# A change to a kernel

A Trainium2 kernel in Tile for eight cores. Each change is traced through the code before it is run; then its result is given, and at the end why.

## The inputs

From the reference program:

~~~python
D_MODEL = 1024
BATCH = 1
SEQ = 1024
DEPTH = 1
D_MIX = D_MODEL
SB_HEADS = 8
HEAD_DIM = 64
SB_WIDTH = SB_HEADS * HEAD_DIM
CONV_GROUPS = 8
CONV_WIDTH = D_MIX - SB_WIDTH
CONV_K = 3
SB_BLOCK = 128
N_KEYS = 128
N_EXPERTS = N_KEYS * N_KEYS
PEER_HEADS = 8
PEER_DK = 256
D_HALF = PEER_DK // 2
PEER_TOPK = 16
PEER_CHUNK = 128
EPS = 1e-6
kernel_name = "hymba_sb_conv_peer_block"
_drawn_inputs = setup_float32
def setup_float32(seed: int = 0) -> dict:
    key = jax.random.key(0)
    ks = jax.random.split(key, 14)
    f32 = jnp.float32
    nrm = lambda k, shape, s: jax.random.normal(k, shape, f32) * s
    gain = lambda k, shape: 1.0 + 0.02 * jax.random.normal(k, shape, f32)
    return {
        "x": jax.random.normal(ks[0], (BATCH, SEQ, D_MODEL), f32),
        "mix_norm_g": gain(ks[1], (DEPTH, D_MODEL)),
        "w_in": nrm(ks[2], (DEPTH, D_MODEL, 3 * SB_WIDTH + 3 * CONV_WIDTH), D_MODEL ** -0.5),
        "conv_w": nrm(ks[3], (DEPTH, CONV_K, CONV_WIDTH), 0.5),
        "conv_b": nrm(ks[4], (DEPTH, CONV_WIDTH), 0.02),
        "attn_out_g": gain(ks[5], (DEPTH, SB_WIDTH)),
        "conv_out_g": gain(ks[6], (DEPTH, CONV_WIDTH)),
        "w_out": nrm(ks[7], (DEPTH, D_MIX, D_MODEL), D_MIX ** -0.5),
        "ffn_norm_g": gain(ks[8], (DEPTH, D_MODEL)),
        "peer_wq": nrm(ks[9], (DEPTH, D_MODEL, PEER_HEADS * PEER_DK), D_MODEL ** -0.5),
        "peer_keys": nrm(ks[10], (DEPTH, 2, PEER_HEADS, N_KEYS, D_HALF), D_HALF ** -0.5),
        "peer_u": nrm(ks[11], (DEPTH, N_EXPERTS, D_MODEL), D_MODEL ** -0.5),
        "peer_v": nrm(ks[12], (DEPTH, N_EXPERTS, D_MODEL), 0.5),
        "final_norm_g": gain(ks[13], (D_MODEL,)),
    }
def setup_float32(seed=0):
    import zlib
    import numpy as np
    out = dict(_drawn_inputs(seed))
    spreads = {}
    factors = {}
    for name, (base, spread) in spreads.items():
        noise = np.random.default_rng([zlib.crc32(name.encode()), seed]).standard_normal(out[name].shape)
        drawn = base * np.exp(spread * noise) if base else spread * noise
        out[name] = __import__('jax').numpy.asarray(drawn.astype(out[name].dtype))
    for name, factor in factors.items():
        out[name] = (out[name] * factor).astype(out[name].dtype)
    return out
def setup_inputs():
    return {k: jnp.asarray(v).astype(jnp.bfloat16) for k, v in setup_float32(0).items()}
~~~

## The kernel

This version passes the check below.

~~~python
import concourse.bass as bass
from concourse import mybir
from concourse.kernels.custom_comms.mesh import tile_mesh_reducescatter_device
ACT = mybir.ActivationFunctionType
OP = mybir.AluOpType
BF = mybir.dt.bfloat16
F32 = mybir.dt.float32
I32 = mybir.dt.int32
AX = mybir.AxisListType
GROUPS = [list(range(8))]
def input_shard_spec():
    return {
        "peer_u": (None, ("core_a", "core_b", "hbm"), None),
        "peer_v": (None, ("core_a", "core_b", "hbm"), None),
    }
def kernel(tc, ins, outs):
    nc = tc.nc
    x_d = ins["x"][0]
    w_in_d = ins["w_in"][0]
    w_out_d = ins["w_out"][0]
    wq_d = ins["peer_wq"][0]
    keys_d = ins["peer_keys"][0]
    u_d = ins["peer_u"][0]
    v_d = ins["peer_v"][0]
    out_d = outs[0][0]
    pid = nc.sync.partition_id()
    def exchange(out_ap, in_ap, stream=None, **pat):
        with tc.collective(replica_groups=GROUPS, shared_outs=[out_ap], sems=1, stream=stream) as cc:
            (recv,) = cc.sems
            inc = cc.remote_dma_broadcast_einops(out_ap, in_ap, remote_sem=recv, **pat)
            cc.wait_inc(recv, inc, acquire=[out_ap])
    pers_cm = tc.sbuf_pool(name="pers", bufs=1)
    pers = pers_cm.__enter__()
    ps_cm = tc.psum_pool(name="psum", bufs=1)
    ps = ps_cm.__enter__()
    def mm_tile(shape=(128, 512), dt=F32):
        return ps.tile(list(shape), dt, name="mm", tag="mm", bufs=3)
    def ut_tile(shape=(128, 8, 128), dt=BF):
        return ps.tile(list(shape), dt, name="ut", tag="ut", bufs=2)
    def av_tile(shape=(128, 512), dt=F32):
        return ps.tile(list(shape), dt, name="av", tag="av", bufs=1)
    def w_tile(shape=(128, 512), dt=F32):
        return ps.tile(list(shape), dt, name="wps", tag="wps", bufs=2)
    def after(inst, target):
        tc.add_manual_dep(inst.ins, target.ins.name, mybir.DependencyInfo(mybir.DependencyClass.Sync, mybir.DependencyReason.DATA), reason="order")
    ut_cm = tc.sbuf_pool(name="utp", bufs=1, side="right")
    utp = ut_cm.__enter__()
    wsrc = pers.tile([128, 512], BF, name="wsrc")
    nc.vector.memset(wsrc[:], 0.0)
    negones = pers.tile([128, 128], BF, name="negones")
    nc.vector.memset(negones[:], -1.0)
    df = pers.tile([128, 128], F32, name="df")
    di = ii = pers.tile([128, 128], I32, name="ii")
    nc.gpsimd.iota(di[:], [[1, 128]], base=0, channel_multiplier=-1)
    nc.vector.tensor_copy(df[:], di[:])
    ident = pers.tile([128, 128], BF, name="ident")
    nc.vector.tensor_single_scalar(ident[:], df[:], 0.0, op=OP.is_equal)
    mhalf = pers.tile([128, 1], F32, name="mhalf")
    nc.vector.memset(mhalf[:], -0.5)
    nc.gpsimd.iota(ii[:], [[1, 128]], base=0, channel_multiplier=0)
    cmask = pers.tile([128, 128], BF, name="cmask")
    negL = pers.tile([128, 128], BF, name="negL")
    half2 = pers.tile([128, 2], BF, name="half2")
    pair = pers.tile([128, 128], F32, name="pair")
    identf = pers.tile([128, 128], F32, name="identf")
    iot = pers.tile([128, 128, 16], BF, name="iot")
    def consts_attention():
        nc.vector.tensor_single_scalar(cmask[:], df[:], 0.0, op=OP.is_gt)
        nc.vector.tensor_scalar(negL[:], df[:], 0.0, -1.0, op0=OP.is_le, op1=OP.mult)
        nc.vector.memset(half2[:], 0.0)
        nc.vector.memset(half2[0:64, 0:1], 1.0)
        nc.vector.memset(half2[64:128, 1:2], 1.0)
    def consts_late(tmp):
        iob = tmp.tile([128, 128], BF, name="iob")
        nc.vector.tensor_copy(iob[:], ii[:])
        nc.vector.tensor_copy(iot[:], iob[:].unsqueeze(2).to_broadcast([128, 128, 16]))
        nc.vector.memset(eps[:], 1e-6)
        pai = tmp.tile([128, 64], I32, name="pai")
        nc.gpsimd.iota(pai[:], [[0, 64]], base=0, channel_multiplier=1)
        nc.vector.tensor_scalar(pai[:], pai[:], 15, 2, op0=OP.bitwise_and, op1=OP.logical_shift_left)
        paf = tmp.tile([128, 64], F32, name="paf")
        iaf = tmp.tile([128, 64], F32, name="iaf")
        nc.vector.tensor_copy(paf[:], pai[:])
        nc.vector.tensor_copy(iaf[:], ii[:, 0:64])
        nc.vector.tensor_tensor(out=paf[:], in0=iaf[:], in1=paf[:], op=OP.subtract)
        for dq in range(4):
            nc.vector.tensor_single_scalar(sel[:, dq, :], paf[:], float(dq), op=OP.is_equal)
        pmi = tmp.tile([64, 64], I32, name="pmi")
        nc.gpsimd.iota(pmi[:], [[0, 64]], base=0, channel_multiplier=1)
        nc.vector.tensor_single_scalar(pmi[:], pmi[:], 2, op=OP.logical_shift_right)
        pmf = tmp.tile([64, 64], F32, name="pmf")
        nc.vector.tensor_copy(pmf[:], pmi[:])
        iof = tmp.tile([64, 64], F32, name="iof")
        nc.vector.tensor_single_scalar(pmi[:], ii[0:64, 0:64], 2, op=OP.logical_shift_right)
        nc.vector.tensor_copy(iof[:], pmi[:])
        nc.vector.tensor_tensor(out=pair4[:], in0=iof[:], in1=pmf[:], op=OP.is_equal)
    def spread_gain(tmp):
        s4i = tmp.tile([4, 64], I32, name="s4i")
        nc.vector.tensor_single_scalar(s4i[:], ii[0:4, 0:64], 3, op=OP.bitwise_and)
        s4f = tmp.tile([4, 64], F32, name="s4f")
        nc.vector.tensor_copy(s4f[:], s4i[:])
        sel4 = tmp.tile([4, 64], BF, name="sel4")
        nc.vector.tensor_scalar(sel4[:], s4f[:], df[0:4, 0:1], 0.0, op0=OP.add, op1=OP.is_equal)
        fgp = w_tile([64, 256])
        nc.tensor.matmul(fgp[:], lhsT=sel4[:], rhs=fraw[:], start=True, stop=True)
        nc.vector.tensor_copy(fg[:], fgp[:])
    UT = utp.tile([128, 16, 8, 128], BF, name="UT")
    xn_all = [utp.tile([128, 8, 8, 64], BF, name=f"xn_all{h}") for h in range(2)]
    xnT = [pers.tile([128, 8, 64], BF, name=f"xnT{h}") for h in range(2)]
    x1 = [pers.tile([128, 512], F32, name=f"x1_{h}") for h in range(2)]
    keysT = pers.tile([128, 16, 128], BF, name="keysT")
    fg = pers.tile([64, 256], BF, name="fg")
    sel = pers.tile([128, 4, 64], BF, name="sel")
    pair4 = pers.tile([64, 64], F32, name="pair4")
    eps = pers.tile([64, 1], F32, name="eps")
    dr_cm = tc.tile_pool(name="dram", bufs=1, space=bass.MemoryType.DRAM)
    dr = dr_cm.__enter__()
    x1d = [dr.tile([64, 1024], F32, name=f"x1d{h}") for h in range(2)]
    gT = pers.tile([128, 24], F32, name="gT")
    cT = pers.tile([128, 4], F32, name="cT")
    def rstd(ms, scale, rows):
        t = pers.tile([128, ms.shape[1]], F32, name="rs_t", tag="rs_t", bufs=4)
        r = pers.tile([128, ms.shape[1]], F32, name="rs_r", tag="rs_r", bufs=4)
        nc.vector.tensor_scalar(t[:rows], ms, scale, 1e-6, op0=OP.mult, op1=OP.add)
        nc.gpsimd.tensor_tensor(out=r[:rows], in0=t[:rows], in1=mhalf[:rows].to_broadcast([rows, ms.shape[1]]), op=OP.pow)
        return r
    mid_cm = tc.sbuf_pool(name="mid", bufs=1)
    mid = mid_cm.__enter__()
    wq = [mid.tile([128, 4, 2048], BF, name=f"wq{k}", offset=16384 * k) for k in range(2)]
    wout = mid.tile([128, 8, 1024], BF, name="wout", offset=32768)
    us_cm = tc.sbuf_pool(name="ustp", bufs=1, side="right", reuse_waits="tile")
    us = us_cm.__enter__()
    fc_cm = tc.sbuf_pool(name="frontC", bufs=1)
    fc = fc_cm.__enter__()
    fa_cm = tc.sbuf_pool(name="frontA", bufs=1)
    fa = fa_cm.__enter__()
    graw = fc.tile([24, 128], BF, name="graw")
    nc.scalar.dma_start(out=graw[0:8, :], in_=ins["mix_norm_g"][0].rearrange("(r f) -> r f", r=8))
    nc.scalar.dma_start(out=graw[8:16, :], in_=ins["ffn_norm_g"][0].rearrange("(r f) -> r f", r=8))
    nc.scalar.dma_start(out=graw[16:24, 0:64], in_=ins["attn_out_g"][0].rearrange("(r f) -> r f", r=8))
    nc.scalar.dma_start(out=graw[16:24, 64:128], in_=ins["conv_out_g"][0].rearrange("(r f) -> r f", r=8))
    fraw = fc.tile([4, 256], BF, name="fraw")
    nc.scalar.dma_start(out=fraw[:], in_=ins["final_norm_g"].rearrange("(q c) -> q c", q=4))
    craw = fc.tile([4, 128], BF, name="craw")
    nc.gpsimd.memset(craw[:], 0.0)
    xt = []
    def load_x(n):
        t = mid.tile([128, 1024], BF, name=f"xt{n}", offset=2048 * n)
        nc.sync.dma_start(out=t[:], in_=x_d[n * 128:(n + 1) * 128, :])
        xt.append(t)
    wS = fa.tile([128, 8, 3, 2, 64], BF, name="wS")
    w_in_v = w_in_d.rearrange("(c p) (s f) -> p c s f", p=128, s=6)
    def load_w(s):
        nc.sync.dma_start(out=wS[:, :, s % 3, s // 3, :], in_=w_in_v[:, :, s, bass.ds(pid * 64, 64)])
    load_x(0)
    load_x(1)
    load_w(0)
    load_w(3)
    load_x(2)
    load_x(3)
    for s in (1, 4, 2, 5):
        load_w(s)
    nc.sync.dma_start(out=craw[0:3, 64:128], in_=ins["conv_w"][0][:, bass.ds(pid * 64, 64)])
    nc.sync.dma_start(out=craw[3:4, 64:128], in_=ins["conv_b"][:, bass.ds(pid * 64, 64)])
    for n in range(4, 8):
        load_x(n)
    selr = fa.tile([8, 4, 128], BF, name="selr")
    u_v = u_d.rearrange("(j e) d -> j e d", e=128)
    ust = []
    def load_u(j):
        t = us.tile([128, 1024], BF, name="ust", tag="ust", bufs=12)
        d = nc.sync.dma_start(out=t[:], in_=u_v[j])
        if j >= 6:
            after(d, sqi[0])
        ust.append(t)
    x_own = []
    for h in range(2):
        t = fc.tile([128, 512], BF, name=f"xown{h}")
        for dh in range(2):
            nc.sync.dma_start(out=t[64 * dh:64 * dh + 64, :], in_=x_d[bass.ds(pid * 64 + 512 * h, 64), dh * 512:(dh + 1) * 512])
        x_own.append(t)
    for r0 in (0, 4):
        for part in range(2):
            nc.sync.dma_start(out=wout[64 * part:64 * part + 64, r0:r0 + 4], in_=w_out_d[512 * part + 64 * r0:512 * part + 64 * r0 + 256, :].rearrange("(r p) d -> p r d", p=64))
    for j in range(6):
        load_u(j)
    kraw = us.tile([128, 16, 128], BF, name="kraw")
    wq_v = wq_d.rearrange("(c p) n -> p c n", p=128)
    def load_wq(c, target):
        after(nc.sync.dma_start(out=wq[c // 4][:, c % 4, :], in_=wq_v[:, c, :]), target)
    def load_rest():
        for j in range(6, 16):
            load_u(j)
        for two in range(2):
            nc.sync.dma_start(out=kraw[:, two::2, :], in_=keys_d[two].rearrange("h n d -> n h d"))
    def ut_group(j, eng="v"):
        tp = ut_tile()
        for c in range(8):
            nc.tensor.transpose(tp[:, c, :], ust[j][:, c * 128:(c + 1) * 128], ident[:])
        if eng == "a":
            nc.scalar.copy(UT[:, j], tp[:])
        else:
            nc.vector.tensor_copy(UT[:, j], tp[:])
    def keys_group(q):
        tp = ut_tile()
        for k in range(8):
            nc.tensor.transpose(tp[:, k, :], kraw[:, q * 8 + k, :], ident[:])
        nc.vector.tensor_copy(keysT[:, q * 8:(q + 1) * 8, :], tp[:])
    ms_cm = tc.manual_schedule(engines={mybir.EngineType.PE, mybir.EngineType.DVE, mybir.EngineType.Activation})
    ms_cm.__enter__()
    def warm(n):
        wt = av_tile()
        for k in range(n):
            nc.tensor.matmul(wt[:], lhsT=negones[:], rhs=wsrc[:], start=True, stop=True)
    def gains():
        gps = ut_tile([128, 24])
        nc.tensor.transpose(gps[:], graw[:], ident[0:24, 0:24])
        nc.vector.tensor_copy(gT[:], gps[:])
    def conv_gains():
        gps = ut_tile([128, 4])
        nc.tensor.transpose(gps[:], craw[:], ident[0:4, 0:4])
        nc.vector.tensor_copy(cT[:], gps[:])
    g_mix, g_ffn, g_out = gT[:, 0:8], gT[:, 8:16], gT[:, 16:24]
    def scale_w(g):
        for c in range(8):
            w = wS[:, c, g]
            if c >= 5:
                nc.scalar.activation(w, w, ACT.Copy, scale=g_mix[:, c:c + 1])
            else:
                nc.vector.tensor_scalar(w, w, g_mix[:, c:c + 1], None, op0=OP.mult)
    xT = mid.tile([128, 8, 1024], BF, name="xT", offset=16384)
    pj = [fc.tile([128, 1024], BF, name=f"pj{g}") for g in range(3)]
    ssq = [fa.tile([128, 4], F32, name=f"ss{th}") for th in range(2)]
    rb = [fa.tile([128, 512], F32, name=f"rb{th}") for th in range(2)]
    def xtr(n, eng="v"):
        tp = ut_tile()
        for c in range(8):
            nc.tensor.transpose(tp[:, c, :], xt[n][:, c * 128:(c + 1) * 128], ident[:])
        (nc.scalar.copy if eng == "a" else nc.vector.tensor_copy)(xT[:, :, n * 128:(n + 1) * 128], tp[:])
    def sqx(n, eng="a"):
        acc = ssq[n // 4][:, n % 4:n % 4 + 1]
        if eng == "a":
            junk = fa.tile([128, 1024], BF, name="junk", tag="junk", bufs=1)
            nc.scalar.activation(junk[:], xt[n][:], ACT.Square, accum_out=acc)
        else:
            junkv = fa.tile([128, 1024], BF, name="junkv", tag="junkv", bufs=1)
            nc.vector.tensor_tensor_reduce(out=junkv[:], in0=xt[n][:], in1=xt[n][:], scale=1.0, scalar=0.0, op0=OP.mult, op1=OP.add, accum_out=acc)
    rrow = {}
    def rows_a(th):
        rrow[th] = rstd(ssq[th][:], 1.0 / 1024, 128)
    def rows_b(th):
        r = rrow[th]
        rhl = fa.tile([128, 8], BF, name="rhl", tag="rhl", bufs=2)
        nc.vector.tensor_copy(rhl[:, 0:4], r[:])
        nc.vector.tensor_tensor(out=rhl[:, 4:8], in0=r[:], in1=rhl[:, 0:4], op=OP.subtract)
        rTp = ut_tile([8, 128])
        nc.tensor.transpose(rTp[:], rhl[:], ident[:])
        rTs = fa.tile([8, 128], BF, name="rTs", tag="rTs", bufs=2)
        nc.vector.tensor_copy(rTs[:], rTp[:])
        rrow[th] = rTs
    def rows_c(th):
        rbp = w_tile()
        for k in range(4):
            nc.tensor.matmul(rbp[:, k * 128:(k + 1) * 128], lhsT=selr[:, k, :], rhs=rrow[th][:], start=True, stop=True)
        nc.scalar.copy(rb[th][:], rbp[:])
    pps = {}
    def proj_mm(th, g, hooks={}):
        sl = slice(th * 512, (th + 1) * 512)
        p = pps[th, g] = mm_tile()
        for c in range(8):
            if c in hooks:
                hooks[c](th)
            nc.tensor.matmul(p[:], lhsT=wS[:, c, g].rearrange("p a b -> p (a b)"), rhs=xT[:, c, sl], start=(c == 0), stop=(c == 7))
    def proj_ev(th, g, part=None):
        sl = slice(th * 512, (th + 1) * 512)
        p = pps[th, g]
        if part == "q":
            nc.vector.scalar_tensor_tensor(qz[0:64, sl], p[0:64], 0.125, rb[th][0:64], op0=OP.mult, op1=OP.mult)
        elif part == "g":
            nc.vector.tensor_tensor(out=pj[0][64:128, sl], in0=p[64:128], in1=rb[th][64:128], op=OP.mult)
        else:
            nc.vector.tensor_tensor(out=pj[g][:, sl], in0=p[:], in1=rb[th][:], op=OP.mult)
    qz = fc.tile([128, 1024], BF, name="qz")
    nc.gpsimd.memset(qz[64:128, :], 0.0)
    vt = fc.tile([128, 8, 2, 64], BF, name="vt")
    def vtr(th):
        vps = ut_tile([128, 4, 64])
        for k in range(4):
            n = 4 * th + k
            nc.tensor.transpose(vps[:, k, :], pj[2][0:64, n * 128:(n + 1) * 128], ident[0:64, 0:64])
        nc.scalar.copy(vt[:, 4 * th:4 * th + 4], vps[:].unsqueeze(2).to_broadcast([128, 4, 2, 64]))
    consts_attention()
    nc.vector.tensor_single_scalar(identf[:], df[:], 0.0, op=OP.is_equal)
    nc.vector.tensor_copy(pair[:], identf[:])
    for po in (0, 64):
        nc.vector.tensor_copy(pair[po:po + 64, 64 - po:128 - po], identf[po:po + 64, po:po + 64])
    seltmp = fa.tile([8, 4], F32, name="seltmp")
    nc.vector.tensor_tensor(out=seltmp[:], in0=identf[0:8, 0:4], in1=identf[0:8, 4:8], op=OP.add)
    nc.vector.tensor_copy(selr[:], seltmp[:].unsqueeze(2).to_broadcast([8, 4, 128]))
    warm(8)
    xtr(0)
    sqx(0)
    xtr(1)
    sqx(1)
    gains()
    scale_w(0)
    warm(1)
    xtr(2)
    sqx(2)
    xtr(3)
    sqx(3)
    warm(1)
    rows_a(0)
    scale_w(1)
    fb_cm = tc.sbuf_pool(name="frontB", bufs=1)
    fb = fb_cm.__enter__()
    send = fb.tile([128, 1024], BF, name="send")
    hi = slice(64, 128)
    u = fb.tile([128, 1026], BF, name="u")
    nc.vector.memset(u[hi, 0:2], 0.0)
    dg = fb.tile([128, 3, 128], BF, name="dg")
    def conv_taps():
        conv_gains()
        for k in range(3):
            nc.vector.tensor_scalar(dg[hi, k, :], ident[hi, :], cT[hi, k:k + 1], None, op0=OP.mult)
    def conv_u(h):
        a, b = 512 * h, 512 * h + 512
        nc.vector.tensor_tensor(out=u[hi, a + 2:b + 2], in0=pj[1][hi, a:b], in1=pj[2][hi, a:b], op=OP.mult)
    def conv_y(h):
        a, b = 512 * h, 512 * h + 512
        yp = w_tile()
        for k in range(3):
            nc.tensor.matmul(yp[:], lhsT=dg[hi, k, :], rhs=u[hi, a + k:b + k], start=(k == 0), stop=(k == 2))
        nc.vector.scalar_tensor_tensor(send[hi, a:b], yp[hi], cT[hi, 3:4], pj[0][hi, a:b], op0=OP.add, op1=OP.mult)
    kT = pj[1]
    sp, S = {}, {}
    def z1(h, *js):
        for j in js:
            z_one(h, j)
    def z_one(h, j):
        nj = 4 * h + 4
        c0 = max(0, 128 * j - 512 * h)
        zp = mm_tile()
        nc.tensor.matmul(zp[:, c0:512], lhsT=kT[:, j * 128:(j + 1) * 128], rhs=qz[:, 512 * h + c0:512 * h + 512], start=True, stop=True)
        s_ = fb.tile([128, 512], BF, name="sp", tag="sp", bufs=8)
        nc.scalar.activation(s_[:, c0:512], zp[:, c0:512], ACT.Softplus)
        diag = j >= 4 * h
        if diag:
            nc.vector.tensor_tensor(out=s_[:, c0:c0 + 128], in0=s_[:, c0:c0 + 128], in1=cmask[:], op=OP.mult)
        sp[h, j] = (s_, c0, diag)
        if j == nj - 1:
            S[h, j - 1] = s_
        elif j > 0:
            prev = S[h, j]
            nxt = fb.tile([128, 512], BF, name="S", tag="S", bufs=6)
            e0 = c0
            if diag:
                e0 = c0 + 128
                nc.vector.tensor_copy(nxt[:, c0:e0], s_[:, c0:e0])
            if e0 < 512:
                nc.vector.tensor_tensor(out=nxt[:, e0:512], in0=prev[:, e0:512], in1=s_[:, e0:512], op=OP.add)
            S[h, j - 1] = nxt
    ats = {}
    def logits(h, j):
        s_, c0, diag = sp[h, j]
        lp = mm_tile()
        nc.tensor.matmul(lp[:, c0:512], lhsT=kT[:, j * 128:(j + 1) * 128], rhs=qz[:, 512 * h + c0:512 * h + 512], start=True, stop=False)
        if j < 4 * h + 3:
            c1 = sp[h, j + 1][1]
            nc.tensor.matmul(lp[:, c1:512], lhsT=negones[:], rhs=S[h, j][:, c1:512], start=False, stop=False)
        nc.tensor.matmul(lp[:, c0:512], lhsT=negL[:], rhs=s_[:, c0:512], start=False, stop=True)
        at = fb.tile([128, 512], BF, name="at", tag="at", bufs=4)
        nc.scalar.activation(at[:, c0:512], lp[:, c0:512], ACT.Exp)
        if diag:
            nc.vector.tensor_tensor(out=at[:, c0:c0 + 128], in0=at[:, c0:c0 + 128], in1=cmask[:], op=OP.min)
        ats[h, j] = at
    avp = {}
    def av(h, j):
        s_, c0, diag = sp[h, j]
        if j == 4 * h + 3:
            avp[h] = av_tile()
            nc.tensor.matmul(avp[h][:], lhsT=negones[:], rhs=wsrc[:], start=True, stop=False)
        nc.tensor.matmul(avp[h][:, c0:512], lhsT=vt[:, j].rearrange("p a b -> p (a b)"), rhs=ats[h, j][:, c0:512], start=False, stop=(j == 0))
    rvs = []
    def exch_o(h):
        nc.vector.tensor_copy(send[0:64, h * 512:(h + 1) * 512], avp[h][0:64])
        rv = fb.tile([128, 8, 64], BF, name="rv", tag="rv", bufs=1)
        exchange(rv[:], send[:, h * 512:(h + 1) * 512], rearrange="R p (S t) -> S p R t")
        rvs.append(rv)
    sqi = []
    ogs = {}
    def ogain(h):
        rv = rvs[h]
        rg = fb.tile([128, 8, 64], BF, name="rg", tag="rg", bufs=1)
        nc.vector.tensor_tensor(out=rg[:], in0=rv[:], in1=g_out.unsqueeze(2).to_broadcast([128, 8, 64]), op=OP.mult)
        sq = fb.tile([128, 8, 64], BF, name="sq", tag="sq", bufs=1)
        sqi.append(nc.vector.tensor_tensor(out=sq[:], in0=rv[:], in1=rv[:], op=OP.mult))
        ogs[h] = rg, sq
    def oproj(h):
        rg, sq = ogs[h]
        sps = ut_tile([128, 2], F32)
        wps = [w_tile() for _ in range(2)]
        for r in range(8):
            for part in range(2):
                rows_ = slice(64 * part, 64 * part + 64)
                for dh in range(2):
                    nc.tensor.matmul(wps[part][64 * dh:64 * dh + 64, :], lhsT=rg[rows_, r, :], rhs=wout[rows_, r, dh * 512:(dh + 1) * 512], start=(r == 0), stop=(r == 7))
            if r == 1:
                for dh in range(2):
                    for r2_ in range(8):
                        nc.tensor.matmul(sps[64 * dh:64 * dh + 64], lhsT=sq[:, r2_, :], rhs=half2[:], start=(r2_ == 0), stop=(r2_ == 7))
        rr = rstd(sps[:], 1.0 / 512, 128)
        acc = x1[h]
        nc.vector.scalar_tensor_tensor(acc[:], wps[0][:], rr[:, 0:1], x_own[h][:], op0=OP.mult, op1=OP.add)
        nc.vector.scalar_tensor_tensor(acc[:], wps[1][:], rr[:, 1:2], acc[:], op0=OP.mult, op1=OP.add)
        for dh in range(2):
            nc.sync.dma_start(out=x1d[h][:, dh * 512:(dh + 1) * 512], in_=acc[64 * dh:64 * dh + 64, :])
    xnf = [fb.tile([128, 512], F32, name="xnf", tag="xnf", bufs=1) for h in range(2)]
    ss2s = {}
    def fnorm_a(h):
        acc = x1[h]
        junk2 = fb.tile([128, 512], BF, name="junk2", tag="junk2", bufs=1)
        ss2 = fb.tile([128, 1], F32, name="ss2", tag="ss2", bufs=2)
        nc.scalar.activation(junk2[:], acc[:], ACT.Square, accum_out=ss2[:])
        ss2s[h] = ss2
    def fnorm(h):
        acc = x1[h]
        ss2 = ss2s[h]
        sp2 = ut_tile([128, 1], F32)
        nc.tensor.matmul(sp2[:], lhsT=pair[:], rhs=ss2[:], start=True, stop=True)
        r2 = rstd(sp2[:], 1.0 / 1024, 128)
        nc.vector.tensor_scalar(xnf[h][:], acc[:], r2[:, 0:1], None, op0=OP.mult)
    def xntr(h):
        tp = ut_tile([128, 4, 128], F32)
        for k in range(4):
            nc.tensor.transpose(tp[:, k, :], xnf[h][:, k * 128:(k + 1) * 128], identf[:])
        i = nc.vector.tensor_tensor(out=xnT[h][:].rearrange("p (dh k) t -> p k dh t", dh=2), in0=tp[:].rearrange("p k (dh t) -> p k dh t", dh=2), in1=g_ffn.rearrange("p (dh k) -> p k dh", dh=2).unsqueeze(3).to_broadcast([128, 4, 2, 64]), op=OP.mult)
        exchange(xn_all[h][:], xnT[h][:], repeat="R p c i -> S p R c i")
        return i
    proj_mm(0, 0)
    def rows_b0(th):
        rows_b(th)
        scale_w(2)
        sqx(4)
    proj_mm(0, 1, {4: rows_b0, 6: rows_c})
    proj_ev(0, 0, "q")
    proj_ev(0, 1)
    xtr(4)
    xtr(5)
    proj_ev(0, 0, "g")
    z1(0, 3, 2, 1, 0)
    logits(0, 3)
    logits(0, 2)
    proj_mm(0, 2)
    spread_gain(fa)
    sqx(5)
    sqx(6)
    conv_taps()
    proj_ev(0, 2)
    conv_u(0)
    logits(0, 1)
    logits(0, 0)
    vtr(0)
    xtr(6)
    xtr(7, "a")
    sqx(7)
    conv_y(0)
    av(0, 3)
    av(0, 2)
    av(0, 1)
    av(0, 0)
    exch_o(0)
    rows_a(1)
    proj_mm(1, 0)
    proj_mm(1, 1, {1: rows_b, 5: rows_c})
    ogain(0)
    ut_group(0)
    proj_ev(1, 0, "q")
    proj_ev(1, 1)
    oproj(0)
    load_rest()
    z1(1, 7, 6)
    ut_group(1, "a")
    proj_ev(1, 0, "g")
    z1(1, 5)
    ut_group(2)
    z1(1, 4)
    fnorm_a(0)
    proj_mm(1, 2)
    proj_ev(1, 2)
    z1(1, 3)
    fnorm(0)
    ut_group(3, "a")
    z1(1, 2)
    ut_group(4)
    z1(1, 1)
    conv_u(1)
    xn_i = xntr(0)
    for c in range(4):
        load_wq(c, xn_i)
    z1(1, 0)
    ut_group(5)
    vtr(1)
    conv_y(1)
    logits(1, 7)
    ut_group(6)
    logits(1, 6)
    ut_group(7)
    logits(1, 5)
    av(1, 7)
    av(1, 6)
    logits(1, 4)
    ut_group(8)
    av(1, 5)
    logits(1, 3)
    ut_group(9)
    av(1, 4)
    logits(1, 2)
    ut_group(10)
    av(1, 3)
    logits(1, 1)
    ut_group(11)
    av(1, 2)
    logits(1, 0)
    ut_group(12)
    av(1, 1)
    ut_group(13)
    av(1, 0)
    exch_o(1)
    ut_group(14, "a")
    ut_group(15)
    keys_group(0)
    keys_group(1)
    us_cm.__exit__(None, None, None)
    gp_cm = tc.sbuf_pool(name="gp", bufs=1, side="right", reuse_waits="tile")
    gp = gp_cm.__enter__()
    G = gp.tile([128, 16, 8, 128], BF, name="G")
    def up(h, j):
        p = mm_tile()
        for c in range(8):
            nc.tensor.matmul(p[:], lhsT=UT[:, j, c, :], rhs=xn_all[h][:, :, c, :], start=(c == 0), stop=(c == 7))
        nc.scalar.activation(G[:, j, 4 * h:4 * h + 4, :].rearrange("p q (r a) -> p r q a", r=8), p[:].rearrange("p (r q a) -> p r q a", r=8, q=4), ACT.Gelu_apprx_tanh)
    up(0, 0)
    ogain(1)
    oproj(1)
    for c in range(4, 8):
        load_wq(c, sqi[1])
    fnorm_a(1)
    up(0, 1)
    up(0, 2)
    fnorm(1)
    up(0, 3)
    xntr(1)
    consts_late(fa)
    up(0, 4)
    up(0, 5)
    fb_cm.__exit__(None, None, None)
    fa_cm.__exit__(None, None, None)
    fc_cm.__exit__(None, None, None)
    gq_cm = tc.sbuf_pool(name="gq", bufs=1, side="right", reuse_waits="tile")
    gq = gq_cm.__enter__()
    qTt = gq.tile([128, 16, 128], BF, name="qTt")
    sc = gq.tile([128, 16, 128], F32, name="sc")
    sci = sc[:].bitcast(I32)
    def qproj(g):
        p = w_tile([128, 4, 128])
        for k in range(4):
            hc = g * 4 + k
            for h in range(2):
                for c in range(8):
                    nc.tensor.matmul(p[:, k, h * 64:(h + 1) * 64], lhsT=wq[c // 4][:, c % 4, hc * 128:(hc + 1) * 128], rhs=xnT[h][:, c, :], start=(c == 0), stop=(c == 7))
        nc.vector.tensor_copy(qTt[:, g * 4:(g + 1) * 4, :], p[:])
    def scores(g):
        p = ut_tile([128, 4, 128], F32)
        for k in range(4):
            hc = g * 4 + k
            nc.tensor.matmul(p[:, k, :], lhsT=qTt[:, hc, :], rhs=keysT[:, hc, :], start=True, stop=True)
        nc.vector.scalar_tensor_tensor(sci[:, g * 4:(g + 1) * 4, :], p[:].bitcast(I32), -128, ii[:].unsqueeze(1).to_broadcast([128, 4, 128]), op0=OP.bitwise_and, op1=OP.bitwise_or)
    qproj(0)
    for g in range(1, 4):
        qproj(g)
        scores(g - 1)
    up(0, 6)
    scores(3)
    ms_cm.__exit__(None, None, None)
    mid_cm.__exit__(None, None, None)
    late_cm = tc.sbuf_pool(name="late", bufs=1, reuse_waits="tile")
    late = late_cm.__enter__()
    V = late.tile([128, 16, 1024], BF, name="V")
    v_v = v_d.rearrange("(j e) d -> e j d", e=128)
    for j in range(0, 16, 4):
        nc.sync.dma_start(out=V[:, j:j + 4, :], in_=v_v[:, j:j + 4, :])
    wrt = [late.tile([128, 8, 16, 32], BF, name="wr", tag="wr", bufs=2) for _ in range(4)]
    rt_cm = tc.sbuf_pool(name="routing", bufs=1, reuse_waits="tile")
    rtp_ = rt_cm.__enter__()
    ws = [rtp_.tile([128, 128, 32], BF, name="ws", tag="ws", bufs=2) for _ in range(4)]
    vals = rtp_.tile([128, 16, 16], F32, name="vals")
    for hc in range(16):
        nc.vector.max(out=vals[:, hc, 0:8], in_=sc[:, hc, :])
        nc.vector.match_replace(out=sc[:, hc, :], in_to_replace=vals[:, hc, 0:8], in_values=sc[:, hc, :], imm_value=-3.0e38)
        nc.vector.max(out=vals[:, hc, 8:16], in_=sc[:, hc, :])
    vv = vals[:].rearrange("p (h two) k -> p h two k", two=2)
    vi = rtp_.tile([128, 16, 16], I32, name="vi")
    nc.vector.tensor_single_scalar(vi[:], vals[:].bitcast(I32), 127, op=OP.bitwise_and)
    viv = vi[:].rearrange("p (h two) k -> p h two k", two=2)
    i1s = rtp_.tile([128, 8, 16], I32, name="i1s")
    nc.vector.tensor_single_scalar(i1s[:], viv[:, :, 0, :], 7, op=OP.logical_shift_left)
    cand = rtp_.tile([128, 8, 16, 16], F32, name="cand")
    ci2 = sc[:].rearrange("p x n -> p (x n)").bitcast(I32)
    ci4 = ci2.rearrange("p (h a b) -> p h a b", h=8, a=16)
    off = rtp_.tile([128, 16], F32, name="off")
    nc.vector.tensor_copy(off[:], vals[:, :, 3])
    vo = rtp_.tile([128, 16, 16], F32, name="vo")
    nc.vector.tensor_tensor(out=vo[:], in0=vals[:], in1=off[:].unsqueeze(2).to_broadcast([128, 16, 16]), op=OP.subtract)
    vov = vo[:].rearrange("p (h two) k -> p h two k", two=2)
    nc.vector.tensor_single_scalar(vov[:, :, 0, :], vov[:, :, 0, :], 1.0 / 64, op=OP.add)
    B4 = [128, 8, 16, 16]
    nc.vector.tensor_tensor(out=cand[:], in0=vov[:, :, 0, :].unsqueeze(3).to_broadcast(B4), in1=vov[:, :, 1, :].unsqueeze(2).to_broadcast(B4), op=OP.add)
    nc.vector.tensor_tensor(out=ci4, in0=i1s[:].unsqueeze(3).to_broadcast(B4), in1=viv[:, :, 1, :].unsqueeze(2).to_broadcast(B4), op=OP.bitwise_or)
    cf = cand[:].rearrange("p h a b -> p (h a b)").bitcast(I32)
    nc.vector.scalar_tensor_tensor(cf, cf, -16384, ci2, op0=OP.bitwise_and, op1=OP.bitwise_or)
    best = rtp_.tile([128, 8, 16], F32, name="best")
    for hh in range(8):
        cv = cand[:, hh].rearrange("p a b -> p (a b)")
        nc.vector.max(out=best[:, hh, 0:8], in_=cv)
        nc.vector.match_replace(out=cv, in_to_replace=best[:, hh, 0:8], in_values=cv, imm_value=-3.0e38)
        nc.vector.max(out=best[:, hh, 8:16], in_=cv)
    bi = best[:].bitcast(I32)
    r1i = rtp_.tile([128, 128], I32, name="r1i")
    r2i = rtp_.tile([128, 128], I32, name="r2i")
    bif = bi.rearrange("p h k -> p (h k)")
    nc.vector.tensor_scalar(r1i[:], bif, 7, 127, op0=OP.logical_shift_right, op1=OP.bitwise_and)
    nc.vector.tensor_single_scalar(r2i[:], bif, 127, op=OP.bitwise_and)
    rt = rtp_.tile([128, 3, 128], BF, name="rt")
    nc.vector.tensor_copy(rt[:, 0, :], r1i[:])
    nc.vector.tensor_copy(rt[:, 1, :], r2i[:])
    ex = rtp_.tile([128, 8, 16], F32, name="ex")
    nc.vector.tensor_tensor(out=ex[:], in0=best[:], in1=best[:, :, 0:1].to_broadcast([128, 8, 16]), op=OP.subtract)
    th_ = rtp_.tile([128, 8, 16], F32, name="th_")
    nc.scalar.activation(th_[:], ex[:], ACT.Tanh, scale=0.5)
    nc.vector.tensor_scalar(ex[:], th_[:], -1.0, 1.0, op0=OP.mult, op1=OP.add)
    nc.vector.reciprocal(ex[:], ex[:])
    nc.vector.scalar_tensor_tensor(ex[:], th_[:], 1.0, ex[:], op0=OP.add, op1=OP.mult)
    sm = rtp_.tile([128, 8], F32, name="sm")
    nc.vector.tensor_reduce(out=sm[:], in_=ex[:], axis=AX.X, op=OP.add)
    nc.vector.reciprocal(sm[:], sm[:])
    nc.vector.tensor_tensor(out=rt[:, 2, :].rearrange("p (h k) -> p h k", h=8), in0=ex[:], in1=sm[:].unsqueeze(2).to_broadcast([128, 8, 16]), op=OP.mult)
    rtp = ut_tile([128, 3, 128])
    for k in range(3):
        nc.tensor.transpose(rtp[:, k, :], rt[:, k, :], ident[:])
    rT = rtp_.tile([128, 3, 128], BF, name="rT")
    nc.vector.tensor_copy(rT[:], rtp[:])
    wr = []
    for q in range(4):
        for t16 in range(2):
            o2 = rtp_.tile([128, 128, 16], BF, name="o2", tag="o2", bufs=2)
            o1 = rtp_.tile([128, 128, 16], BF, name="o1", tag="o1", bufs=2)
            tsl = slice(q * 32 + t16 * 16, q * 32 + t16 * 16 + 16)
            col = lambda k: rT[:, k, tsl].unsqueeze(1).to_broadcast([128, 128, 16])
            nc.vector.tensor_tensor(out=o2[:], in0=iot[:], in1=col(1), op=OP.is_equal)
            nc.vector.tensor_tensor(out=o1[:], in0=iot[:], in1=col(0), op=OP.is_equal)
            nc.vector.tensor_tensor(out=o1[:], in0=o1[:], in1=col(2), op=OP.mult)
            for t4 in range(4):
                wp = w_tile([128, 4, 128])
                for k in range(4):
                    nc.tensor.matmul(wp[:, k, :], lhsT=o2[:, :, t4 * 4 + k], rhs=o1[:, :, t4 * 4 + k], start=True, stop=True)
                tb = t16 * 16 + t4 * 4
                nc.scalar.copy(ws[q][:, :, tb:tb + 4].rearrange("p i t -> p t i"), wp[:])
        wrq = wrt[q]
        exchange(wrq[:].rearrange("p r j t -> p r (j t)"), ws[q][:].rearrange("p (s j) t -> p s (j t)", s=8), rearrange="R p S x -> S p R x")
        wr.append(wrq)
    rt_cm.__exit__(None, None, None)
    for h in range(2):
        for j in range(16):
            if h or j > 6:
                up(h, j)
    def gate(pc):
        q, o = pc // 2, (pc % 2) * 16
        g3 = G[:, :, pc, :].rearrange("p j (r a) -> p j r a", r=8)
        nc.vector.tensor_tensor(out=g3, in0=g3, in1=wr[q][:, :, :, o:o + 16].rearrange("p r j a -> p j r a"), op=OP.mult)
    for pc in range(4):
        gate(pc)
    gq_cm.__exit__(None, None, None)
    tail_cm = tc.sbuf_pool(name="tail", bufs=1, side="right", reuse_waits="tile")
    tail = tail_cm.__enter__()
    og_cm = tc.sbuf_pool(name="ogp", bufs=1, reuse_waits="tile")
    ogp = og_cm.__enter__()
    xqs = {}
    def load_x1(pc):
        h, pp = pc // 4, pc % 4
        xqs[pc] = tail.tile([64, 256], F32, name="x1q", tag="x1q", bufs=2)
        nc.sync.dma_start(out=xqs[pc][:], in_=x1d[h][16 * pp:16 * pp + 16, :].rearrange("t (q c) -> (t q) c", q=4))
    rps, pbs, stores = {}, {}, []
    def down(pc, dh, between=None):
        if dh == 0:
            pbs[pc] = tail.tile([128, 1024], BF, name="pb", tag="pb", bufs=3)
        pb = pbs[pc]
        dp = mm_tile()
        for j in range(16):
            if j == 7 and between:
                between()
            nc.tensor.matmul(dp[:], lhsT=G[:, j, pc, :], rhs=V[:, j, dh * 512:(dh + 1) * 512], start=(j == 0), stop=(j == 15))
        o = 512 * dh
        if pc == 7 and dh == 1:
            nc.scalar.copy(pb[:, o:o + 256], dp[:, 0:256])
            pbs["end"] = nc.vector.tensor_copy(pb[:, o + 256:o + 512], dp[:, 256:512])
        elif dh == 0:
            nc.scalar.copy(pb[:, 0:512], dp[:])
        else:
            nc.vector.tensor_copy(pb[:, 512:1024], dp[:])
    def spread(pc):
        rps[pc] = tail.tile([64, 256], BF, name="rp", tag="rp", bufs=2)
        tile_mesh_reducescatter_device(tc, rps[pc][:], pbs[pc][:], "R (S a) (q c) -> S (a q) c", {"q": 4}, replica_groups=GROUPS)
    def spread_half(pc, dh):
        if dh == 0:
            rps[pc] = tail.tile([128, 1024], BF, name="rl", tag="rl", bufs=1)
        sl = slice(512 * dh, 512 * dh + 512)
        exchange(rps[pc][:, sl], pbs[pc][:, sl], rearrange="R (S a) d -> S (R a) d")
    sss = {}
    def finish_a(pc):
        xq = xqs[pc]
        add = rps[pc]
        if pc == 7:
            add = av_tile([64, 256])
            for dq in range(4):
                nc.tensor.matmul(add[:], lhsT=sel[:, dq, :], rhs=rps[pc][:, dq * 256:(dq + 1) * 256], start=(dq == 0), stop=(dq == 3))
        nc.vector.tensor_tensor(out=xq[:], in0=add[:], in1=xq[:], op=OP.add)
        junk3 = tail.tile([64, 256], BF, name="junk3", tag="junk3", bufs=1)
        ss3 = tail.tile([64, 1], F32, name="ss3", tag="ss3", bufs=2)
        nc.scalar.activation(junk3[:], xq[:], ACT.Square, accum_out=ss3[:])
        sss[pc] = ss3
    def finish_b(pc):
        h, pp = pc // 4, pc % 4
        ss3 = sss[pc]
        sp3 = ut_tile([64, 1], F32)
        nc.tensor.matmul(sp3[:], lhsT=pair4[:], rhs=ss3[:], start=True, stop=True)
        r3 = tail.tile([64, 1], F32, name="r3", tag="r3", bufs=2)
        nc.scalar.activation(r3[:], sp3[:], ACT.Sqrt, scale=1.0 / 1024, bias=eps[:])
        nc.vector.reciprocal(r3[:], r3[:])
        ob = tail.tile([64, 256], BF, name="ob", tag="ob", bufs=2)
        nc.vector.scalar_tensor_tensor(ob[:], xqs[pc][:], r3[:, 0:1], fg[:], op0=OP.mult, op1=OP.mult)
        og = ogp.tile([64, 8, 256], BF, name="og", tag="og", bufs=2)
        exchange(og[:], ob[:], "out", repeat="R p d -> S p R d")
        o_v = out_d.rearrange("(h r i) (q d) -> h i q r d", h=2, r=8, q=4)
        def store():
            return nc.sync.dma_start(out=o_v[h, 16 * pp:16 * pp + 16].rearrange("i q r d -> (i q) r d"), in_=og[:])
        if pc == 6:
            stores.append(store)
        else:
            store()
    ET = mybir.EngineType
    with tc.manual_schedule(engines={ET.PE, ET.DVE, ET.Activation}):
        load_x1(0)
        warm_r = tail.tile([64, 1], F32, name="warm_r")
        nc.scalar.activation(warm_r[:], eps[:], ACT.Sqrt)
        down(0, 0)
        down(0, 1)
        spread(0)
        for pc in range(1, 8):
            if pc in (1, 2, 3, 4):
                gate(pc + 3)
            load_x1(pc)
            down(pc, 0)
            finish_a(pc - 1)
            if pc == 7:
                spread_half(7, 0)
            down(pc, 1, lambda: finish_b(pc - 1))
            if pc == 7:
                spread_half(7, 1)
                after(stores[0](), pbs["end"])
            else:
                spread(pc)
        finish_a(7)
        finish_b(7)
    og_cm.__exit__(None, None, None)
    late_cm.__exit__(None, None, None)
    tail_cm.__exit__(None, None, None)
    gp_cm.__exit__(None, None, None)
    ut_cm.__exit__(None, None, None)
    ps_cm.__exit__(None, None, None)
    dr_cm.__exit__(None, None, None)
    pers_cm.__exit__(None, None, None)
~~~

## The check

Each version is built for the chip and then run in the instruction-level simulator with its race detector on. The run must end, and the outputs must be finite and agree with the reference within bounds. A version can fail by a data race, a semaphore race, a deadlock, NaN or inf, wrong values, a read of memory that it has not written, or a refusal by the build. The simulator fills memory that was never written with NaN and refuses most reads of bytes that still belong to an earlier tile. Tile gives a tile its slot at its first write; tiles of one tag take their slots in the order in which the code first writes them, while other ready work may be reordered; a deadlock over slots is found when the kernel is built. The race detector takes semaphore waits and drains, with what follows from them, as order. Queue order serves between TensorE's matmuls and transposes, except in the row-tile case below; on another engine it does not order a compute instruction's write after an earlier compute instruction's read, whatever the distance. It also counts as data races, when nothing orders them, two engines on one PSUM bank and 32-partition quadrant, reads included; two matmuls from different row tiles of one tiling mode into one bank and quadrant; and two Pool instructions in which different Q7 cores both read or both write the same 16 partitions, the cores being counted from each operand's start partition. A wait on an engine's compute instruction covers its earlier compute instructions. Most reads of SBUF or PSUM bytes last written under another tensor's name are refused, padding included.

## Change 1, to the kernel above

~~~diff
--- before.py
+++ after.py
@@ -152,7 +152,9 @@
     w_in_v = w_in_d.rearrange("(c p) (s f) -> p c s f", p=128, s=6)
     def load_w(s):
         nc.sync.dma_start(out=wS[:, :, s % 3, s // 3, :], in_=w_in_v[:, :, s, bass.ds(pid * 64, 64)])
+    xo = mid.tile([64, 1024], BF, name="xo", offset=26624)
     load_x(0)
+    nc.sync.dma_start(out=xo[:], in_=x_d[bass.ds(pid * 64 + 512, 64), :])
     load_x(1)
     load_w(0)
     load_w(3)
@@ -162,8 +164,6 @@
         load_w(s)
     nc.sync.dma_start(out=craw[0:3, 64:128], in_=ins["conv_w"][0][:, bass.ds(pid * 64, 64)])
     nc.sync.dma_start(out=craw[3:4, 64:128], in_=ins["conv_b"][:, bass.ds(pid * 64, 64)])
-    for n in range(4, 8):
-        load_x(n)
     selr = fa.tile([8, 4, 128], BF, name="selr")
     u_v = u_d.rearrange("(j e) d -> j e d", e=128)
     ust = []
@@ -228,9 +228,10 @@
                 nc.scalar.activation(w, w, ACT.Copy, scale=g_mix[:, c:c + 1])
             else:
                 nc.vector.tensor_scalar(w, w, g_mix[:, c:c + 1], None, op0=OP.mult)
-    xT = mid.tile([128, 8, 1024], BF, name="xT", offset=16384)
+    xT = mid.tile([128, 8, 512], BF, name="xT", offset=8192)
+    xa = mid.tile([128, 8, 10, 64], BF, name="xa", offset=16384)
     pj = [fc.tile([128, 1024], BF, name=f"pj{g}") for g in range(3)]
-    ssq = [fa.tile([128, 4], F32, name=f"ss{th}") for th in range(2)]
+    ssq = [fa.tile([128, 4], F32, name="ss0"), fa.tile([64, 1], F32, name="ss1")]
     rb = [fa.tile([128, 512], F32, name=f"rb{th}") for th in range(2)]
     def xtr(n, eng="v"):
         tp = ut_tile()
@@ -248,6 +249,33 @@
     rrow = {}
     def rows_a(th):
         rrow[th] = rstd(ssq[th][:], 1.0 / 1024, 128)
+    pay = mid.tile([128, 10, 64], BF, name="pay", offset=30720)
+    own = {}
+    def own_a():
+        junkv = mid.tile([64, 1024], BF, name="junkv", offset=28672)
+        nc.vector.tensor_tensor_reduce(out=junkv[:], in0=xo[:], in1=xo[:], scale=1.0, scalar=0.0, op0=OP.mult, op1=OP.add, accum_out=ssq[1][:])
+        own["r"] = rstd(ssq[1][:], 1.0 / 1024, 64)
+        own["tp"] = ut_tile([128, 8, 64])
+        for c in range(8):
+            nc.tensor.transpose(own["tp"][:, c, :], xo[:, c * 128:(c + 1) * 128], ident[0:64, 0:64])
+    def own_b():
+        nc.vector.tensor_copy(pay[:, 0:8, :], own["tp"][:])
+        r = own["r"]
+        rh = fa.tile([64, 2], F32, name="rh")
+        rhb = fa.tile([64, 1], BF, name="rhb")
+        nc.vector.tensor_copy(rhb[:], r[0:64])
+        nc.vector.tensor_copy(rh[:, 0:1], rhb[:])
+        nc.vector.tensor_tensor(out=rh[:, 1:2], in0=r[0:64], in1=rh[:, 0:1], op=OP.subtract)
+        own["dg"] = fa.tile([64, 2, 64], BF, name="dgr")
+        for k in range(2):
+            nc.vector.tensor_scalar(own["dg"][:, k, :], ident[0:64, 0:64], rh[:, k:k + 1], -1.0, op0=OP.mult, op1=OP.mult)
+    def own_c(th=None):
+        bp = w_tile([128, 2, 64])
+        nc.tensor.matmul(bp[:].rearrange("p a b -> p (a b)"), lhsT=negones[0:64, :], rhs=own["dg"][:].rearrange("p a b -> p (a b)"), start=True, stop=True)
+        nc.vector.tensor_copy(pay[:, 8:10, :], bp[:])
+        exchange(xa[:], pay[:], repeat="R p c t -> S p R c t")
+    def rows_own():
+        nc.vector.tensor_tensor(out=rb[1][:].rearrange("p (r t) -> p r t", r=8), in0=xa[:, :, 8, :], in1=xa[:, :, 9, :], op=OP.add)
     def rows_b(th):
         r = rrow[th]
         rhl = fa.tile([128, 8], BF, name="rhl", tag="rhl", bufs=2)
@@ -270,7 +298,7 @@
         for c in range(8):
             if c in hooks:
                 hooks[c](th)
-            nc.tensor.matmul(p[:], lhsT=wS[:, c, g].rearrange("p a b -> p (a b)"), rhs=xT[:, c, sl], start=(c == 0), stop=(c == 7))
+            nc.tensor.matmul(p[:], lhsT=wS[:, c, g].rearrange("p a b -> p (a b)"), rhs=xa[:, :, c, :] if th else xT[:, c, :], start=(c == 0), stop=(c == 7))
     def proj_ev(th, g, part=None):
         sl = slice(th * 512, (th + 1) * 512)
         p = pps[th, g]
@@ -297,7 +325,8 @@
     seltmp = fa.tile([8, 4], F32, name="seltmp")
     nc.vector.tensor_tensor(out=seltmp[:], in0=identf[0:8, 0:4], in1=identf[0:8, 4:8], op=OP.add)
     nc.vector.tensor_copy(selr[:], seltmp[:].unsqueeze(2).to_broadcast([8, 4, 128]))
-    warm(8)
+    warm(7)
+    own_a()
     xtr(0)
     sqx(0)
     xtr(1)
@@ -437,51 +466,43 @@
         i = nc.vector.tensor_tensor(out=xnT[h][:].rearrange("p (dh k) t -> p k dh t", dh=2), in0=tp[:].rearrange("p k (dh t) -> p k dh t", dh=2), in1=g_ffn.rearrange("p (dh k) -> p k dh", dh=2).unsqueeze(3).to_broadcast([128, 4, 2, 64]), op=OP.mult)
         exchange(xn_all[h][:], xnT[h][:], repeat="R p c i -> S p R c i")
         return i
+    own_b()
     proj_mm(0, 0)
     def rows_b0(th):
         rows_b(th)
         scale_w(2)
-        sqx(4)
-    proj_mm(0, 1, {4: rows_b0, 6: rows_c})
+    proj_mm(0, 1, {2: own_c, 4: rows_b0, 6: rows_c})
     proj_ev(0, 0, "q")
     proj_ev(0, 1)
-    xtr(4)
-    xtr(5)
     proj_ev(0, 0, "g")
     z1(0, 3, 2, 1, 0)
     logits(0, 3)
     logits(0, 2)
     proj_mm(0, 2)
     spread_gain(fa)
-    sqx(5)
-    sqx(6)
     conv_taps()
     proj_ev(0, 2)
     conv_u(0)
     logits(0, 1)
     logits(0, 0)
     vtr(0)
-    xtr(6)
-    xtr(7, "a")
-    sqx(7)
     conv_y(0)
     av(0, 3)
     av(0, 2)
     av(0, 1)
     av(0, 0)
     exch_o(0)
-    rows_a(1)
+    rows_own()
     proj_mm(1, 0)
-    proj_mm(1, 1, {1: rows_b, 5: rows_c})
+    proj_ev(1, 0)
+    proj_mm(1, 1)
     ogain(0)
+    proj_ev(1, 1)
     ut_group(0)
-    proj_ev(1, 0, "q")
-    proj_ev(1, 1)
     oproj(0)
     load_rest()
     z1(1, 7, 6)
     ut_group(1, "a")
-    proj_ev(1, 0, "g")
     z1(1, 5)
     ut_group(2)
     z1(1, 4)
~~~

### Trace

1. The hunks in order.
   - The load hunk adds `xo` in `mid` ([64,1024] BF, offset 26624), loaded by the sync queue after `load_x(0)`.
   - The loop of `load_x(n)` for n = 4 to 7 goes.
   - `xT` shrinks to [128,8,512] at offset 8192. `xa` [128,8,10,64] is new at 16384, and `ssq[1]` becomes [64,1].
   - `pay` (30720), `junkv` (28672), `own_a`, `own_b`, `own_c` and `rows_own` are new. They use tag `ut` (`own["tp"]`), tag `wps` (`bp`), small `fa` tiles and one more `exchange`.
   - `proj_mm` takes its rhs from `xa` when th is 1.
   - `warm(8)` becomes `warm(7)` followed by `own_a()`, ahead of `xtr(0)`.
   - In the main sequence, `own_b()` precedes `proj_mm(0, 0)` and `own_c` is a hook at c = 2. All `xtr` and `sqx` calls for 4 to 7 go. `rows_own()` replaces `rows_a(1)`, and `proj_ev(1, 0)` replaces the "q" and "g" calls.

2. Bytes in `mid`, per partition. The tiles `xt0` to `xt3` hold 0 to 8192. `xT` is 8·512·2 = 8192, so it ends at 16384. `xa` is 8·10·64·2 = 10240, so it ends at 26624. `xo` ends at 28672 and `junkv` at 30720. `pay` is 1280 and ends at 32000, below `wout` at 32768. No two of these overlap. The `wq` tiles do lie over them, but their loads are held by `after(..., xn_i)` or `after(..., sqi[1])`, and the DMAs come through Tile's releases of the older tiles.

3. Is the half row arithmetic right? `xo` holds tokens 512 + 64·pid onward. `exchange(xa[:], pay[:], repeat="R p c t -> S p R c t")` puts rank R's block at `xa[:, R]`, so the eight blocks are tokens 512 to 1023 in order. The rhs `xa[:, :, c, :]` is 8·64 = 512 columns, one bank of F32. For the scale, `own["dg"]` is −diag(r high) and −diag(r low). The `negones[0:64, :]` matmul sums over 64 partitions and gives +r on all 128, in columns 8 and 9. `rows_own` adds them into the F32 `rb[1]`. Values and shapes agree.

4. Are the new operands legal? `own_a` transposes BF [64,128] with `ident[0:64, 0:64]` into BF PSUM [128,64], 8·64·2 = 1024 bytes, inside one bank. `accum_out` is F32. The `pow` on GpSimd reads SBUF only. `bp` is read by Vector with one PSUM input. These raise nothing.

5. What does `own["tp"]` do to the `ut` slots? The line is `ps.tile(list(shape), dt, name="ut", tag="ut", bufs=2)`. The tags take 3 + 2 + 1 + 2 = 8 banks, so all of PSUM's eight banks, as the Trainium skill's PSUM page counts them, are spoken for and `ut` has two slots. Tiles of that tag get slots in the order of their first writes on TensorE:
   - `own_a`: `own["tp"]`, slot 0.
   - `xtr(0)`: `tp`, slot 1.
   - `xtr(1)`: `tp`, needing whichever slot is released first.
   - Then `gains`, `xtr(2)` and `xtr(3)`.

6. When is each released? `xtr(0)`'s tile is read by `nc.vector.tensor_copy(xT[:, :, 0:128], tp[:])`, which comes directly after its transposes. So slot 1 can come free while `own["tp"]` still holds slot 0. The only reader of `own["tp"]` is `nc.vector.tensor_copy(pay[:, 0:8, :], own["tp"][:])` in `own_b`. That call is written after `xtr(0)` to `xtr(3)`, `gains`, `scale_w(0)`, `rows_a(0)` and `scale_w(1)`.

7. Is there a cycle, then? It depends on whether the third tile takes the slot after the oldest or any free slot. If slots rotate, `xtr(1)` takes slot 0. Its transposes wait for the copy in `own_b`. That copy lies on Vector behind `xtr(1)`'s own copy, because `ms_cm = tc.manual_schedule(engines={PE, DVE, Activation})` was entered earlier and fixes Vector to written order. `xtr(1)`'s copy waits for `xtr(1)`'s transposes, and the cycle closes. If any free slot serves, `xtr(1)`, `gains`, `xtr(2)` and `xtr(3)` all run through slot 1, one after another, and `own_b` is reached. Tile is described as allocating from a free pool, which allows the second reading.

8. Passing code as a test of the two readings: in `oproj`, `sps` is written and read within the call, and `rows_b`, `xntr` and the rest do likewise. `wps = [w_tile() for _ in range(2)]` holds two slots and both are read in order. No printed `ut` tile outlives two later ones, so the `ut` tiles close neither reading. The cycle remains possible, not certain.

9. Who writes `qz[0:64, 512:1024]`? Before the change, `proj_ev(1, 0, "q")` did, through `nc.vector.scalar_tensor_tensor(qz[0:64, sl], p[0:64], 0.125, ...)`. The new call is `proj_ev(1, 0)`, with `part=None`. It takes the last branch, `nc.vector.tensor_tensor(out=pj[g][:, sl], in0=p[:], in1=rb[th][:], op=OP.mult)`, and writes `pj[0][:, 512:1024]` on all partitions. The body of `proj_ev` is untouched by the diff.

10. Other writers of `qz`: `nc.gpsimd.memset(qz[64:128, :], 0.0)` covers only the upper partitions. `proj_ev(0, 0, "q")` covers only columns 0 to 511. Nothing else writes it, so partitions 0 to 63 of columns 512 to 1023 have no writer.

11. First read: `z1(1, 7, 6)` calls `z_one(1, 7)`, where c0 = 896 − 512 = 384. The matmul takes `rhs=qz[:, 896:1024]`, all 128 partitions, 64 of them unwritten. j = 6 reads from 768, and j = 4 down to 0 read all 512 columns. `logits(1, j)` reads the same bytes. `qz` belongs to `frontC`, and no earlier tile of another name is seen to fill that space, so the bytes hold the NaN fill. This fault is met on every schedule that gets this far.

12. Remaining places, briefly. `pj[0][64:128]` for the second half is still written, which serves `conv_y(1)`. `proj_ev(1, 1)` and `proj_ev(1, 2)` are unchanged in effect. `mm` has three slots, and `proj_ev(1, 0)` now frees its tile sooner. `own_c`'s `bp` takes a `wps` slot and is read at once on Vector, before `rows_c`'s `rbp`.

13. Weighing. The missing query write in steps 9 to 11 is certain from the printed lines. It surfaces as a read of never written memory, or as NaN if the read is let through. The slot cycle of steps 5 to 8 would be found earlier, at the build, but only if the two `ut` slots are handed out in rotation. `own["tp"]` pins one slot across four `xtr` calls and `gains`, and a free second slot lets them proceed under the free pool. The forecast is therefore a failure at `z_one(1, 7)` through unwritten `qz`, with the build deadlock as the main alternative.

Verdict before the run: it reads memory that it has not written, or goes out of bounds (chance of passing: 2 in 100).

### Result

The version read memory that it had not written, or went out of bounds.

~~~text
concourse.bass_interp.WorkerFailure: Worker process crashed during simulation: 1 (exit code 1), 2 (exit code 1), 3 (exit code 1), 4 (exit code 1), 5 (exit code 1), 6 (exit code 1), 7 (exit code 1), 8 (exit code 1)
Worker 1 raised RuntimeError: Attempt to read data for sbuf tensor qz_221 (id: 64) accessed memory that's partially uninitialized
(The other workers' errors are in this exception's `raised`, and on stderr.)
~~~

## Trying a fix

Steps 9 to 11 found this fault: `qz_221` in the message is the tile `qz`, whose partitions 0 to 63 lack their second half. A repair must restore the scaled query write and the gate write.

~~~diff
--- before.py
+++ after.py
@@ -495,5 +495,6 @@
     rows_own()
     proj_mm(1, 0)
-    proj_ev(1, 0)
+    proj_ev(1, 0, "q")
+    proj_ev(1, 0, "g")
     proj_mm(1, 1)
     ogain(0)
~~~

The "q" call writes `qz[0:64, 512:1024]` with the factor 0.125, and the "g" call keeps `pj[0][64:128]` for `conv_y(1)`. Both read the same `mm` tile directly after its matmuls, so no slot is held longer than two Vector instructions and no space is added. The build passed, so the slot cycle is gone. What remains is a race or wrong values around `xa` or `rb[1]`, hidden so far; the arithmetic of step 3 speaks against it. Chance of passing: 87 in 100.

The patched version passed the check.

The run confirms that the missing query write was the fault, and no second one showed; the patched version was not run on a chip. The patch cures it and gives up only the single evacuation call. The cause's "must restore" is false for "the gate write": `proj_ev(1, 0)` still made it. The forecast's "the slot cycle is gone" should read that none existed. The code shows no other place to mend.

## Why change 1 failed

The rule comes from the check's text: for most reads, this matmul's included, bytes must be written before they are read. Before the change, `proj_ev(1, 0, "q")` protected these reads by writing the scaled queries of the second half ahead of `z1(1, 7, 6)`. A chip would be harmed as well: by the code, the second half's scores would be computed from whatever those bytes held, never from the queries (not run).

The trace in hindsight. The forecast was right. Steps 9 to 11 decided it, by following `part=None` to the last branch and listing the writers of `qz`. Step 8 holds for the passing code that it tests: there the read of each `ut` tile is written before the next tile of that tag. In the changed code `own["tp"]` outlives five: `xtr(0)`, `xtr(1)`, `gains`, `xtr(2)`, `xtr(3)`. Step 13's "across four `xtr` calls and `gains`" is right in count; the slot cycle it kept, under a condition, as main alternative does not occur. The build gave a program that ran, and the patched version keeps `own["tp"]` in the same place, so the doubt of steps 5 to 8, left on a guess about slot rotation, is settled.

To carry over. When a call with a mode argument is replaced by the default form, follow the branch it now takes and list, for each buffer the old branch wrote, who still writes each partition and column range before its next read.
